# A change to a kernel

A Trainium2 kernel in Tile. Each change is traced through the code before it is run; then its result is given, and at the end why.

## The inputs

From the reference program:

~~~python
D_MODEL = 2048
BATCH = 1
SEQ = 128
DEPTH = 2
DEC_BATCH = 1
DEC_SEQ = 256
PAST_LEN = 128
GRID_W = 64
HEAD_DIM = 128
ROPE_QUARTER = HEAD_DIM // 4
ROPE_THETA = 10000.0
NORM_EPS = 1e-6
Q_BLOCK = 128
A_HEADS = 8
A_DK = 128
A_DV = 128
A_CHUNK = 32
A_W = A_HEADS * A_DV
B_HEADS = 8
B_KV_HEADS = 2
B_GROUP = B_HEADS // B_KV_HEADS
B_W = B_HEADS * HEAD_DIM
C_HEADS = 16
C_KV_HEADS = 4
C_GROUP = C_HEADS // C_KV_HEADS
C_W = C_HEADS * HEAD_DIM
WINDOW = 128
L0_SIZES = (A_HEADS * A_DK, A_HEADS * A_DK, A_HEADS * A_DK, A_W, A_W,
            B_W, B_KV_HEADS * HEAD_DIM, B_KV_HEADS * HEAD_DIM, B_W)
L0_IN = 3 * A_HEADS * A_DK + 2 * A_W + 2 * B_W + 2 * B_KV_HEADS * HEAD_DIM
L1_SIZES = (C_W, C_KV_HEADS * HEAD_DIM, C_KV_HEADS * HEAD_DIM, C_W)
L1_IN = 2 * C_W + 2 * C_KV_HEADS * HEAD_DIM
kernel_name = "hybrid_hgrn2_axialgqa_swa_prefix_dit_step"
_drawn_inputs = setup_inputs
def setup_inputs(seed: int = 0) -> dict:
    key = jax.random.key(seed)
    ks = jax.random.split(key, 32)
    D = D_MODEL
    def nrm(k, shape, s):
        return jax.random.normal(k, shape, jnp.float32) * s
    return {
        "x_prompt": nrm(ks[0], (BATCH, SEQ, D), 1.0),
        "x_sample": nrm(ks[1], (DEC_BATCH, DEC_SEQ, D), 1.0),
        "state_l0_hgrn": nrm(ks[2], (DEC_BATCH, 2, A_HEADS, A_DK, A_DV), 0.5),
        "cache_l0_k": nrm(ks[3], (DEC_BATCH, PAST_LEN, B_KV_HEADS, HEAD_DIM), 1.0),
        "cache_l0_v": nrm(ks[4], (DEC_BATCH, PAST_LEN, B_KV_HEADS, HEAD_DIM), 1.0),
        "cache_l1_k": nrm(ks[5], (DEC_BATCH, PAST_LEN, C_KV_HEADS, HEAD_DIM), 1.0),
        "cache_l1_v": nrm(ks[6], (DEC_BATCH, PAST_LEN, C_KV_HEADS, HEAD_DIM), 1.0),
        "c": nrm(ks[7], (DEC_BATCH, D), 1.0),
        "c_ctx": nrm(ks[8], (D,), 1.0),
        "lb_gamma": nrm(ks[9], (DEPTH + 1, 2, A_HEADS * A_DK), 0.1),
        "l0_norm": 1.0 + nrm(ks[10], (D,), 0.1),
        "l0_w_mod": nrm(ks[11], (D, 3 * D), D ** -0.5),
        "l0_b_mod": nrm(ks[12], (3 * D,), 0.02),
        "l0_w_in": nrm(ks[13], (D, L0_IN), D ** -0.5),
        "l0_w_out": nrm(ks[14], (A_W + B_W, D), (A_W + B_W) ** -0.5),
        "l0_a_onorm": 1.0 + nrm(ks[15], (A_DV,), 0.1),
        "l0_b_qnorm": 1.0 + nrm(ks[16], (HEAD_DIM,), 0.1),
        "l0_b_knorm": 1.0 + nrm(ks[17], (HEAD_DIM,), 0.1),
        "l1_norm": 1.0 + nrm(ks[18], (D,), 0.1),
        "l1_w_mod": nrm(ks[19], (D, 3 * D), D ** -0.5),
        "l1_b_mod": nrm(ks[20], (3 * D,), 0.02),
        "l1_w_in": nrm(ks[21], (D, L1_IN), D ** -0.5),
        "l1_w_out": nrm(ks[22], (C_W, D), C_W ** -0.5),
        "l1_c_qnorm": 1.0 + nrm(ks[23], (HEAD_DIM,), 0.1),
        "l1_c_knorm": 1.0 + nrm(ks[24], (HEAD_DIM,), 0.1),
        "l1_c_sink": nrm(ks[25], (C_HEADS,), 0.5),
    }
def setup_inputs(seed=0):
    import zlib
    import numpy as np
    out = dict(_drawn_inputs(seed))
    spreads = {}
    factors = {'state_l0_hgrn': 22.838,
     'cache_l0_k': 3.755,
     'cache_l0_v': 3.163,
     'l0_b_qnorm': 8.0,
     'l1_c_qnorm': 8.0,
     'l1_c_sink': 8.0}
    for name, (base, spread) in spreads.items():
        noise = np.random.default_rng([zlib.crc32(name.encode()), seed]).standard_normal(out[name].shape)
        drawn = base * np.exp(spread * noise) if base else spread * noise
        out[name] = jnp.asarray(drawn.astype(out[name].dtype))
    for name, factor in factors.items():
        out[name] = (out[name] * factor).astype(out[name].dtype)
    return out
~~~

## The kernel

This version passes the check below. Parts that the changes do not touch are left out, as marked.

~~~python
from contextlib import ExitStack
import concourse.bass as bass
import concourse.tile as tile
from concourse import mybir
from concourse._compat import with_exitstack
F32 = mybir.dt.float32
F32R = mybir.dt.float32r
U8 = mybir.dt.uint8
AF = mybir.ActivationFunctionType
ALU = mybir.AluOpType
AX = mybir.AxisListType
P = 128
D = 2048
KT = D // P
T = 384
EPS = 1e-6
NEG = -1e30
BOOST = 100000
RATE = 1.2
RATE0 = 0.6
RAWB = 4
HIB = 3
LOB = 2
T2B = 2
LAG = 2
PB = 2
SRAW = 3
RATE1 = 0.9
WEIGHT = 0.2
RATE2 = 0.6
RATE3 = 0.6
MRAWB = 2
START = ((0, 1), (1, 3), (3, 6), (6, 10), (10, 16))
C_ID, C_ONE, C_SCAN, C_SEL, C_ALL = 0, 128, 256, 640, 646
C_COS, C_SIN, C_ALL2 = 0, 256, 512
@with_exitstack
def trunk_kernel(ctx: ExitStack, tc: tile.TileContext, I, O):
    nc = tc.nc
    PSUM = bass.MemoryType.PSUM
    cpool = ctx.enter_context(tc.tile_pool(name="cpool", bufs=1))
    wpool = ctx.enter_context(tc.tile_pool(name="wpool", bufs=1))
    hpool = ctx.enter_context(tc.tile_pool(name="hpool", bufs=1))
    tpool = ctx.enter_context(tc.tile_pool(name="tpool", bufs=1))
    mpool = ctx.enter_context(tc.tile_pool(name="mpool", bufs=1))
    st_ctx = ctx.enter_context(ExitStack())
    spool = st_ctx.enter_context(tc.tile_pool(name="spool", bufs=1))
    psm = ctx.enter_context(tc.tile_pool(name="psm", bufs=4, space=PSUM))
    psx = ctx.enter_context(tc.tile_pool(name="psx", bufs=4, space=PSUM))
    uid = [0]
    def nm(s):
        uid[0] += 1
        return f"{s}_{uid[0]}"
    def px():
        return psx.tile([P, 512], F32, tag="px", name=nm("px"))
    def t6(tag, dt=F32):
        return tpool.tile([P, 1536], dt, tag=f"t{tag}", name=nm(f"t{tag}"))
    def small(n, tag="sm", bufs=3):
        return mpool.tile([P, n], F32, tag=f"{tag}{n}", name=nm(tag), bufs=bufs)
    queue, due, pace = [], [], [0.0, 0.0]
    def later(n, f):
        while len(due) <= n:
            due.append([])
        due[n].append(f)
    def step():
        if due:
            for f in due.pop(0):
                f()
        while queue:
            try:
                pace[0] -= WEIGHT * (next(queue[0]) or 0)
                return
            except StopIteration:
                queue.pop(0)
    def drain():
        while queue or due:
            step()
    ct = cpool.tile([P, C_ALL], F32, name="ct")
    nc.sync.dma_start(ct, I["consts"])
    ident = ct[:, C_ID:C_ID + P]
    ones = ct[:, C_ONE:C_ONE + P]
    one1 = ct[:, C_ONE:C_ONE + 1]
    scanm = ct[:, C_SCAN:C_SCAN + T]
    sel, sel4 = ct[:, C_SEL:C_SEL + 2], ct[:, C_SEL + 2:C_SEL + 6]
    nhalf = cpool.tile([P, 48], F32, name="nhalf")
    nc.vector.memset(nhalf, -0.5)
    def load_x(tag, g, eng):
        t = t6(tag).rearrange("p (b c) -> p b c", b=3)
        cs = slice(g * 512, (g + 1) * 512)
        eng.dma_start(t[:, 0, :], I["x_prompt"][0, :, cs])
        eng.dma_start(t[:, 1:3, :], I["x_sample"][0, :, cs].rearrange("(b p) c -> p b c", p=P))
        return t
    xs = [load_x("ABCD"[g], g, nc.sync) for g in range(4)]
    rowc = spool.tile([P, P], F32, name="rowc")
    rowa = spool.tile([P, P], F32, name="rowa")
    nc.scalar.dma_start(rowc[0:16, :], I["c_ctx"].rearrange("(k p) -> k p", p=P))
    nc.scalar.dma_start(rowc[16:32, :], I["c"][0].rearrange("(k p) -> k p", p=P))
    for l in range(2):
        nc.scalar.dma_start(rowa[64 * l:64 * l + 16, :], I[f"l{l}_norm"].rearrange("(k p) -> k p", p=P))
        nc.scalar.dma_start(rowa[64 * l + 16:64 * l + 64, :], I[f"l{l}_b_mod"].rearrange("(k p) -> k p", p=P))
    par = cpool.tile([P, 256], F32, name="par")
    def turn_rows(rows, n, c0):
        pt = px()
        nc.tensor.transpose(pt[:, 0:n], rows[0:n, :], ident[0:n, 0:n])
        nc.vector.tensor_copy(par[:, c0:c0 + n], pt[:, 0:n])
    gcol = [par[:, 128 + 64 * l:128 + 64 * l + 16] for l in range(2)]
    bcol = [par[:, 128 + 64 * l + 16:128 + 64 * l + 64] for l in range(2)]
    turn_rows(rowc, 32, 0)
    cs32 = spool.tile([P, KT * 32], F32, name="cs32").rearrange("p (k c) -> p k c", k=KT)
    nc.vector.memset(cs32, 0.0)
    th = small(32)
    nc.scalar.activation(th, par[:, 0:32], AF.Tanh, scale=0.5)
    nc.vector.scalar_tensor_tensor(out=th, in0=th, scalar=1.0, in1=par[:, 0:32], op0=ALU.add, op1=ALU.mult)
    csil = cpool.tile([P, KT, 2], F32, name="csil")
    thv = th.rearrange("p (c k) -> p k c", c=2)
    nc.vector.tensor_scalar(out=csil, in0=thv, scalar1=0.5, scalar2=None, op0=ALU.mult)
    nc.vector.tensor_copy(cs32[:, :, 0:2], csil)
    mk = cpool.tile([P, 4 * P], U8, name="mk")
    m_ge, m_le, m_gt, m_lt = (mk[:, i * P:(i + 1) * P] for i in range(4))
    lb = cpool.tile([P, 16], F32, name="lb")
    onh = cpool.tile([P, 1], F32, name="onh")
    nsink = cpool.tile([P, 16], F32, name="nsink")
    sink = cpool.tile([P, 16], F32, name="sink")
    def load_params():
        mkf = mpool.tile([P, 512], F32, tag="t2", bufs=T2B, name="mkf")
        nc.gpsimd.dma_start(mkf, I["masks"])
        nc.vector.tensor_copy(mk, mkf)
        rowb = spool.tile([P, P], F32, name="rowb")
# ... lines 128 to 133 left out
        lbe = spool.tile([P, 3, 16], F32, name="lbe")
# ... lines 135 to 146 left out
    def swap(out, a, b):
        for i in range(2):
            nc.vector.tensor_tensor(out=out[..., i, :], in0=a[..., 1 - i, :], in1=b[..., i, :], op=ALU.mult)
    def quart(ap):
        return ap.rearrange("p (a two q) -> p a two q", two=2, q=32)
    def rope_tables(w, cosb, sinb):
        wb = apool.tile([P, P], F32, tag=f"wb_{w[-5:]}", name=nm("wb"))
        nc.gpsimd.dma_start(wb, I[w].partition_broadcast(P))
        cw = apool.tile([P, 2, P], F32, tag=f"cw_{w[-5:]}", name=nm("cw"))
        sw = apool.tile([P, 2, P], F32, tag=f"sw_{w[-5:]}", name=nm("sw"))
        for b in range(2):
            nc.vector.tensor_tensor(out=cw[:, b], in0=cosb[:, b], in1=wb, op=ALU.mult)
            swap(quart(sw[:, b]), quart(wb), quart(sinb[:, b]))
        return wb, cw, sw
    modc = [cpool.tile([P, 48, 2], F32, name=f"modc{l}") for l in range(2)]
    acol = [cpool.tile([P, KT, 2], F32, name=f"acol{l}") for l in range(2)]
    def w_view(w, k0, nk, c0, n=512):
        return w[k0 * P:(k0 + nk) * P, c0:c0 + n].rearrange("(k p) c -> p k c", p=P)
    def mod_cols(l, k0, nk, cp):
        like = (lambda a: a.rearrange("p (h b) c -> p h b c", h=2)) if len(cp.shape) == 4 else (lambda a: a)
        nc.vector.tensor_tensor(
            out=like(modc[l][:, k0:k0 + nk, :]), in0=cp,
            in1=like(bcol[l][:, k0:k0 + nk].unsqueeze(2).broadcast_to([P, nk, 2])), op=ALU.add)
        if KT <= k0 < 2 * KT:
            q = slice(k0 - KT, k0 - KT + nk)
            nc.vector.scalar_tensor_tensor(
                out=acol[l][:, q, :], in0=modc[l][:, k0:k0 + nk, :], scalar=1.0,
                in1=gcol[l][:, q].unsqueeze(2).broadcast_to([P, nk, 2]), op0=ALU.add, op1=ALU.mult)
    csil_g = [csil, csil]
    def mod_acc(l, c0):
        acc = mpool.tile([P, 2, 1024], F32, tag="acc", name=nm("acc"))
        cs = csil_g[l] if c0 >= 2 * D else csil
        for kt in range(KT):
            raw = wpool.tile([P, 1024], F32, tag="mraw", bufs=MRAWB, name=nm("mraw"))
            nc.sync.dma_start(raw, I[f"l{l}_w_mod"][kt * P:kt * P + P, c0:c0 + 1024])
            for c in range(2):
                s = cs[:, kt, c:c + 1]
                if kt == 0:
                    nc.vector.tensor_scalar(out=acc[:, c], in0=raw, scalar1=s, scalar2=None, op0=ALU.mult)
                else:
                    nc.vector.scalar_tensor_tensor(out=acc[:, c], in0=raw, scalar=s, in1=acc[:, c],
                                                   op0=ALU.mult, op1=ALU.add)
            yield
        return acc
    def mod_part(l, k0):
        acc = yield from mod_acc(l, k0 * P)
        ps = px()
        for j in range(4):
            nc.tensor.matmul(ps[32 * j:32 * j + 32, :], lhsT=ones[:, 0:32],
                             rhs=acc[:, j % 2, 512 * (j // 2):512 * (j // 2) + 512], start=True, stop=True)
        ev = mpool.tile([P, 512], F32, tag="t2", bufs=T2B, name=nm("ev"))
        nc.scalar.copy(ev, ps)
        yield
        cp = px()
        for b in range(4):
            nc.tensor.matmul(cp[:, 4 * b:4 * b + 4], lhsT=ev[:, b * P:b * P + P], rhs=sel4, start=True, stop=True)
        mod_cols(l, k0, 8, cp[:, 0:16].rearrange("p (b h c) -> p h b c", b=4, h=2))
        yield
    gates = {}
    def mod_gates(l, g0, tags, ready):
        acc = yield from mod_acc(l, 2 * D + 512 * g0)
        while not ready[0]:
            yield
        for i in range(2):
            bb = mpool.tile([P, 512], F32, tag="t2", bufs=T2B, name=nm("bb"))
            c0 = 2 * D + 512 * (g0 + i)
            nc.gpsimd.dma_start(bb, I[f"l{l}_b_mod"][c0:c0 + 512].partition_broadcast(P))
            gb = t6(tags[i])[:, 0:1024].rearrange("p (c n) -> p c n", c=2)
            for c in range(2):
                ps = px()
                nc.tensor.matmul(ps, lhsT=ones, rhs=acc[:, c, 512 * i:512 * i + 512], start=True, stop=True)
                nc.vector.tensor_tensor(out=gb[:, c], in0=ps, in1=bb, op=ALU.add)
            gates[l, g0 + i] = gb
        yield
    mods, rows, now = [], [], []
    def unit():
        while now or rows or mods:
            if not now:
                now.append((rows or mods).pop(0))
            try:
                next(now[0])
                return
            except StopIteration:
                now.pop()
    def pump():
        pace[0] += pace[1]
        while pace[0] >= 1.0:
            unit()
            pace[0] -= 1.0
    def finish(key):
        while key not in gates:
            unit()
    def finish_mods():
        while mods or now:
            unit()
    def w_piece(pool, tag, bufs, w, kt, nk, c0, n):
        raw = pool.tile([P, nk, n], F32, tag=tag, bufs=bufs, name=nm("raw"))
        nc.sync.dma_start(raw, w_view(w, kt, nk, c0, n))
        hi = wpool.tile([P, nk, n], F32R, tag="whi", bufs=HIB, name=nm("whi"))
        nc.scalar.copy(hi, raw)
        lo = wpool.tile([P, nk, n], F32R, tag="wlo", bufs=LOB, name=nm("wlo"))
        nc.vector.tensor_tensor(out=lo, in0=raw, in1=hi.bitcast(F32), op=ALU.subtract)
        return hi, lo
    def group(w, c0, hq, fm, after=None, n=512):
        nt = 4 if fm else 3
        nk = 1024 // n
        ps = [psm.tile([P, 512], F32, tag="mm", name=nm("mm"))[:, 0:T if fm else n] for _ in range(nt)]
        for kt in range(0, KT, nk):
            hh, hl = hq[kt // 4]
            with tc.high_priority(BOOST):
                hi, lo = w_piece(wpool, "raw", RAWB, w, kt, nk, c0, n)
            for c in range(nt):
                cs = slice(c * P, c * P + P)
                for k in range(nk):
                    kq = kt % 4 + k
                    if fm:
                        ops = ((hi[:, k, cs], hh[:, kq]), (hi[:, k, cs], hl[:, kq]), (lo[:, k, cs], hh[:, kq]))
                    else:
                        ops = ((hh[:, kq, cs], hi[:, k]), (hh[:, kq, cs], lo[:, k]), (hl[:, kq, cs], hi[:, k]))
                    for i, (a, b) in enumerate(ops):
# ... lines 267 to 272 left out
        return ps
    def group_a(w, c0, hq, after=None):
        return group(w, c0, hq, True, after)
    def group_b(w, c0, hq, n=512):
        return group(w, c0, hq, False, n=n)
    def hq_tiles(q):
        return [hpool.tile([P, 4, T], F32R, tag=f"h{s}{q}", name=nm(f"h{s}{q}")) for s in ("h", "l")]
    def sum_sq(ss, x, g):
        for b in range(3):
            junk = mpool.tile([P, 512], F32, tag="t2", bufs=T2B, name=nm("junk"))
            nc.scalar.activation(junk[:, 0:x.shape[2]], x[:, b, :], AF.Square, accum_out=ss[:, b, g:g + 1])
    def turn_x(x, xt, copy):
        for k in range(xt.shape[1]):
            ps = px()
            for b in range(3):
                nc.tensor.transpose(ps[:, b * P:b * P + P], x[:, b, k * P:k * P + P], ident)
            copy(xt[:, k, :], ps[:, 0:T])
    def rpow(out, ss, n, eps):
        nc.vector.tensor_scalar(out=out, in0=ss, scalar1=1.0 / n, scalar2=eps, op0=ALU.mult, op1=ALU.add)
        nc.gpsimd.tensor_tensor(out=out, in0=out, in1=nhalf[:, 0:out.shape[1]], op=ALU.pow)
    def rstd_row(ss, rb=None):
        r = mpool.tile([P, 32], F32, tag="r", name=nm("r"))[:, 0:3]
        nc.vector.tensor_reduce(out=r, in_=ss, axis=AX.X, op=ALU.add)
        rpow(r, r, D, EPS)
        dg = mpool.tile([P, 3, P], F32, tag="t2", bufs=T2B, name=nm("dg"))
        for b in range(3):
            nc.vector.tensor_scalar(out=dg[:, b], in0=ident, scalar1=r[:, b:b + 1], scalar2=None, op0=ALU.mult)
        ps = px()
# ... lines 301 to 305 left out
    CT = ((0, slice(0, P)), (1, slice(P, T)))
    def modulate(l, q, xt, rb, hq=None, parts=((0, 4),)):
        hh, hl = hq_tiles(q) if hq is None else hq
        for k0, k1 in parts:
# ... lines 310 to 319 left out
    def modulate_quick(l, q, xt, rb):
        hh, hl = hq_tiles(q)
        for k in range(4):
            kt = 4 * q + k
            for c, s in CT:
                a, b = acol[l][:, kt, c:c + 1], modc[l][:, kt, c:c + 1]
                nc.vector.scalar_tensor_tensor(out=xt[:, k, s], in0=xt[:, k, s], scalar=a, in1=rb[:, s],
                                               op0=ALU.mult, op1=ALU.mult)
                nc.scalar.activation(hh[:, k, s], xt[:, k, s], AF.Identity, bias=b)
                nc.vector.scalar_tensor_tensor(out=hl[:, k, s], in0=xt[:, k, s], scalar=b,
                                               in1=hh[:, k, s].bitcast(F32), op0=ALU.add, op1=ALU.subtract)
        return hh, hl
    def split(dst, k, src, scale=None):
        hi, lo = dst[0][:, k], dst[1][:, k]
        if scale is None:
            nc.scalar.copy(hi, src)
            nc.vector.tensor_tensor(out=lo, in0=src, in1=hi.bitcast(F32), op=ALU.subtract)
        else:
            nc.scalar.activation(hi, src, AF.Copy, scale=scale)
            nc.vector.scalar_tensor_tensor(out=lo, in0=src, scalar=scale, in1=hi.bitcast(F32), op0=ALU.mult,
                                           op1=ALU.subtract)
    RS = 1.0 / P
    def k_prep(l, kv, kh, vv, tabs, pool, ck, cv):
        wb, cw, sw = tabs
        n = kh * P
        ss = small(3 * kh)
        for b in range(3):
            for h in range(kh):
                junk = mpool.tile([P, 512], F32, tag="t2", bufs=T2B, name=nm("junk"))
                nc.scalar.activation(junk[:, 0:P], kv[:, b, h * P:h * P + P], AF.Square,
                                     accum_out=ss[:, b * kh + h:b * kh + h + 1])
        rpow(ss, ss, P, EPS)
        kc = pool.tile([P, 768], F32, tag="p", bufs=PB, name=nm("ck"))
        nc.gpsimd.dma_start(kc[:, 0:n], ck[0].rearrange("s h d -> s (h d)"))
        for b in range(3):
            k3 = kv[:, b, 0:n].rearrange("p (h d) -> p h d", d=P)
            rb = ss[:, b * kh:(b + 1) * kh].unsqueeze(2).broadcast_to([P, kh, P])
            if b == 0:
                nc.vector.tensor_tensor(out=k3, in0=k3, in1=rb, op=ALU.mult)
                nc.vector.tensor_tensor(out=k3, in0=k3, in1=wb.unsqueeze(1).broadcast_to([P, kh, P]), op=ALU.mult)
            else:
                rope(kv[:, b, 0:n], kh, cw[:, b - 1], sw[:, b - 1])
                nc.vector.tensor_tensor(out=k3, in0=k3, in1=rb, op=ALU.mult)
            yield 0.8 * kh
        nc.gpsimd.dma_start(O[f"k{l}"][0].rearrange("s h d -> s (h d)"), kv[:, 0, 0:n])
        nc.gpsimd.dma_start(O[f"v{l}"][0].rearrange("s h d -> s (h d)"), vv[:, 0, :])
        kT = pool.tile([P, 4, 512], F32, tag="kT", name=nm("kT"))
        for h in range(kh):
            ps = px()
            for i, src in enumerate((kv[:, 1, :], kv[:, 2, :], kc, kv[:, 0, :])):
                nc.tensor.transpose(ps[:, i * P:i * P + P], src[:, h * P:h * P + P], ident)
            nc.scalar.copy(kT[:, h], ps)
        vc = pool.tile([P, 512], F32, tag="cv", name=nm("cv"))
        nc.gpsimd.dma_start(vc[:, 0:n], cv[0].rearrange("s h d -> s (h d)"))
        vs = [vv[:, 1, :], vv[:, 2, :], vc, vv[:, 0, :]]
        return kT, vs
    def rope(x, nh, cw, sw):
        x3 = x.rearrange("p (h d) -> p h d", d=P)
        t2 = mpool.tile([P, 512], F32, tag="t2", bufs=T2B, name=nm("t2"))
        xv = x.rearrange("p (h a two q) -> p h a two q", h=nh, two=2, q=32)
        tv = t2[:, 0:nh * P].rearrange("p (h a two q) -> p h a two q", h=nh, two=2, q=32)
        sv = sw.rearrange("p (a two q) -> p a two q", two=2, q=32).unsqueeze(1).broadcast_to([P, nh, 2, 2, 32])
        for i in range(2):
            nc.vector.tensor_tensor(out=tv[:, :, :, i, :], in0=xv[:, :, :, 1 - i, :], in1=sv[:, :, :, i, :], op=ALU.mult)
        nc.vector.tensor_tensor(out=x3, in0=x3, in1=cw.unsqueeze(1).broadcast_to([P, nh, P]), op=ALU.mult)
        nc.vector.tensor_tensor(out=x, in0=x, in1=t2[:, 0:nh * P], op=ALU.add)
    def q_prep(qr, tabs, tag):
        wb, cw, sw = tabs
        rs = small(12, "rs", 4)
        for b in range(3):
            for h in range(4):
                junk = mpool.tile([P, 512], F32, tag="t2", bufs=T2B, name=nm("junk"))
                nc.scalar.activation(junk[:, 0:P], qr[:, b, h * P:h * P + P], AF.Square,
                                     accum_out=rs[:, 4 * b + h:4 * b + h + 1])
        rpow(rs, rs, 1.0, P * EPS)
        nrs = small(12, "nrs", 4)
        nc.vector.tensor_scalar(out=nrs, in0=rs, scalar1=-1.0, scalar2=None, op0=ALU.mult)
        q3 = qr[:, 0, :].rearrange("p (h d) -> p h d", d=P)
        nc.vector.tensor_tensor(out=q3, in0=q3, in1=wb.unsqueeze(1).broadcast_to([P, 4, P]), op=ALU.mult)
        for b in (1, 2):
            rope(qr[:, b, :], 4, cw[:, b - 1], sw[:, b - 1])
            yield 2.6
        qT = t6(tag).rearrange("p (b c) -> p b c", b=3)
        for b in range(3):
            ps = px()
            for h in range(4):
                nc.tensor.transpose(ps[:, h * P:h * P + P], qr[:, b, h * P:h * P + P], ident)
            nc.scalar.copy(qT[:, b], ps)
        return qT, rs, nrs
    def attend(l, g, units, qT, rs, nrs, kT, vs, oT, pool, pttags):
        def scores(b, hs, ptt):
            n = P if b == 0 else T
            nh = len(hs)
            i = 4 * b + hs[0]
            p = pool.tile([P, 768], F32, tag="p", bufs=PB, name=nm("p"))[:, 0:nh * n].rearrange("p (h k) -> p h k", h=nh)
            mx, nb, sm = (small(nh, t, 4) for t in ("mx", "nb", "sum"))
            ss = []
            if b == 0:
                s = px()
                for j, h in enumerate(hs):
                    nc.tensor.matmul(s[:, j * P:j * P + P], lhsT=qT[:, b, h * P:h * P + P],
                                     rhs=kT[:, g, 3 * P:4 * P], start=True, stop=True)
                    ss.append(s[:, j * P:j * P + P])
                nc.vector.tensor_reduce(out=mx, in_=s.rearrange("p (h k) -> p h k", h=4), axis=AX.X, op=ALU.max)
            else:
                for j, h in enumerate(hs):
                    s = px()
                    nc.tensor.matmul(s[:, 0:n], lhsT=qT[:, b, h * P:h * P + P], rhs=kT[:, g, 0:n], start=True, stop=True)
                    if l == 1:
                        nc.vector.copy_predicated(s[:, P:2 * P] if b == 1 else s[:, 0:P], m_gt if b == 1 else m_lt, neg)
                    nc.vector.tensor_reduce(out=mx[:, j:j + 1], in_=s[:, 0:n], axis=AX.X, op=ALU.max)
                    ss.append(s[:, 0:n])
            nc.vector.tensor_tensor(out=nb, in0=mx, in1=nrs[:, i:i + nh], op=ALU.mult)
            if l == 1:
                sk = slice(4 * g + hs[0], 4 * g + hs[0] + nh)
                nc.vector.tensor_tensor(out=nb, in0=nb, in1=nsink[:, sk], op=ALU.min)
            for j in range(nh):
                nc.scalar.activation(p[:, j], ss[j], AF.Exp, bias=nb[:, j:j + 1], scale=rs[:, i + j:i + j + 1],
                                     accum_out=sm[:, j:j + 1])
            if l == 1:
                nc.vector.tensor_tensor(out=nb, in0=nb, in1=sink[:, sk], op=ALU.add)
                nc.scalar.activation(nb, nb, AF.Exp)
                nc.vector.tensor_tensor(out=sm, in0=sm, in1=nb, op=ALU.add)
            nc.vector.tensor_scalar(out=sm, in0=sm, scalar1=2.0, scalar2=None, op0=ALU.mult)
            nc.vector.reciprocal(sm, sm)
            for j in range(nh):
                nc.scalar.activation(p[:, j], p[:, j], AF.Copy, scale=sm[:, j:j + 1])
            later(LAG, lambda: turn(b, hs, p, ptt))
            if hs[-1] == 3:
                later(LAG + 1, lambda: values(b, ptt))
        def turn(b, hs, p, ptt):
            if b == 0:
                pp = px()
                for j in range(4):
                    nc.tensor.transpose(pp[:, j * P:j * P + P], p[:, j], ident)
                nc.scalar.copy(ptt[:, 0], pp)
                return
            for j, h in enumerate(hs):
                pp = px()
                for k in range(3):
                    nc.tensor.transpose(pp[:, k * P:k * P + P], p[:, j, k * P:k * P + P], ident)
                nc.scalar.copy(ptt[:, :, h * P:h * P + P], pp[:, 0:T].rearrange("p (k c) -> p k c", c=P))
        def values(b, ptt):
            ks = (3,) if b == 0 else (0, 1, 2)
            o = px()
            for j, kb in enumerate(ks):
                nc.tensor.matmul(o, lhsT=vs[kb][:, g * P:g * P + P], rhs=ptt[:, j], start=(j == 0), stop=(j == len(ks) - 1))
            nc.scalar.copy(oT[:, :, b * P:b * P + P], o.rearrange("p (h t) -> p h t", h=4))
        for b in units:
            ptt = t6(pttags[b % 2]).rearrange("p (k c) -> p k c", k=3)
            for hs in ((0, 1, 2, 3),) if b == 0 else ((0, 1), (2, 3)):
                scores(b, hs, ptt)
                yield 1.5
    def gate_fm(ps, out):
      with tc.high_priority(BOOST):
        nc.scalar.activation(out, ps, AF.Tanh, scale=0.5)
        nc.vector.scalar_tensor_tensor(out=out, in0=out, scalar=1.0, in1=ps, op0=ALU.add, op1=ALU.mult)
    ss0 = mpool.tile([P, 3, 4], F32, tag="ssx", name="ss0")
    xT = []
    for g in range(4):
        x = xs[g]
        sum_sq(ss0, x, g)
        xt = t6("EFGH"[g]).rearrange("p (k t) -> p k t", k=4)
        turn_x(x, xt, nc.vector.tensor_copy)
        xT.append(xt)
        if g == 2:
            turn_rows(rowa, P, 128)
    rb0 = rstd_row(ss0, spool.tile([P, T], F32, name="rb0"))
    W0 = I["l0_w_in"]
    vt = [None, None]
    def fm_tile(tag):
        return t6(tag).rearrange("p (h t) -> p h t", t=T)
    def tm_tile(tag):
        return t6(tag).rearrange("p (b c) -> p b c", b=3)
    h0 = [hq_tiles(q) for q in range(4)]
    lf = [[fm_tile("AB"[g]) for g in range(2)], [fm_tile("CD"[g]) for g in range(2)]]
    qs = [fm_tile("KL"[g]) for g in range(2)]
    first = [(lf[0][0], 1024), (lf[1][0], 2048), (lf[0][1], 1536), (lf[1][1], 2560), (qs[0], 0), (qs[1], 512)]
    def pairs(k0, k1):
        out = []
        while k0 < k1:
            out.append((k0, min(2, k1 - k0, 4 - k0 % 4)))
            k0 += out[-1][1]
        return out
    def start_group(acc, c0, k0, k1, copy):
        ps = [psm.tile([P, 512], F32, tag="mm", name=nm("mm")) for _ in range(4)]
        for kt, n in pairs(k0, k1):
            hi, lo = w_piece(spool, "sraw", SRAW, W0, kt, n, c0, 512)
            hh, hl = h0[kt // 4]
            for c in range(4):
                for k in range(n):
                    kq = kt % 4 + k
                    wh, wl = hi[:, k, c * P:c * P + P], lo[:, k, c * P:c * P + P]
                    nc.tensor.matmul(ps[c][:, 0:T], lhsT=wh, rhs=hh[:, kq], start=(kt + k == k0), stop=False)
                    nc.tensor.matmul(ps[c][:, 0:T], lhsT=wh, rhs=hl[:, kq], start=False, stop=False)
                    nc.tensor.matmul(ps[c][:, 0:T], lhsT=wl, rhs=hh[:, kq], start=False, stop=(kt + k == k1 - 1))
            yield
# ... lines 517 to 521 left out
    def start_mod(k0, k1):
        for k, nk in pairs(k0, k1):
            n, k8 = nk * P, 8 // nk
            ps = px()
            for part in range(2):
                for i in range(2 * nk):
                    raw = wpool.tile([P, k8, n], F32, tag="raw", bufs=RAWB, name=nm("mraw"))
# ... lines 529 to 535 left out
            ev = mpool.tile([P, 512], F32, tag="t2", bufs=T2B, name=nm("ev"))
# ... lines 537 to 545 left out
    def start_products(k0, k1):
        for acc, c0 in first:
            yield from start_group(acc, c0, k0, k1, k0 == 0)
# ... lines 549 to 551 left out
    for _ in start_mod(*phases[0]):
# ... lines 553 to 560 left out
        for j, _ in enumerate(start_products(k0, k1)):
# ... lines 562 to 565 left out
        for _ in nxt:
# ... lines 567 to 569 left out
    def evict_tm(ps, t):
        with tc.high_priority(BOOST):
            for b in range(3):
                nc.scalar.copy(t[:, b], ps[b])
    st_ctx.close()
    hg_ctx = ctx.enter_context(ExitStack())
    gpool = hg_ctx.enter_context(tc.tile_pool(name="hgpool", bufs=1))
    attz = [gpool.tile([P, 3, P], F32, name=f"attz{d}") for d in range(2)]
    for d in range(2):
        nc.vector.memset(attz[d], 0.0)
    sso = cpool.tile([P, 2, 3, 4], F32, name="sso")
# ... lines 581 to 598 left out
    def hgrn_heads(g):
        for h in range(4):
            hd = 4 * g + h
            s0 = gpool.tile([P, 2, P], F32, tag="s0", bufs=2, name=nm("s0"))
# ... lines 603 to 612 left out
    def hgrn_decay(g, h, d):
        fs, sc = (0, 1) if d == 0 else (1, 0)
        hg = gpool.tile([P, 3, T], F32, tag="hg", bufs=2, name=nm("hg"))
# ... lines 616 to 642 left out
        Q128 = gpool.tile([P, 2, P], F32, tag="q128", bufs=3, name=nm("q128"))
# ... lines 644 to 646 left out
        def mulb(out, a, f, n):
            nc.vector.tensor_tensor(out=out, in0=a, in1=f.broadcast_to([P, n, 64]), op=ALU.mult)
        kb = slice(0, 2) if d == 0 else slice(0, 3, 2)
# ... lines 650 to 658 left out
    def hgrn_att(g, h, dirs, hold):
# ... lines 660 to 674 left out
        hold["att"] = att = gpool.tile([P, 3, P], F32, tag="att", name=nm("att"))
        nc.vector.tensor_tensor(out=att, in0=attz[0], in1=attz[1], op=ALU.add)
        hold["k4t"] = k4t = gpool.tile([P, 4, P], F32, tag="k4t", name=nm("k4t"))
        nc.scalar.copy(k4t.rearrange("p i s -> p (i s)"), kt_ps)
    def hgrn_state(g, h, dirs, hold, s0):
        hc = slice(h * P, h * P + P)
# ... lines 681 to 684 left out
        so = gpool.tile([P, 2, P], F32, tag="so", name=nm("so"))
        nc.scalar.copy(so, uv[:, :, 0])
        nc.gpsimd.dma_start(O["state"][0, :, 4 * g + h].rearrange("s k v -> k s v"), so)
        hold["s1"] = s1 = gpool.tile([P, 2, P], F32, tag="s1", name=nm("s1"))
# ... lines 689 to 691 left out
    def hgrn_out(g, h, dirs, hold, s0):
        hc = slice(h * P, h * P + P)
        att, s1 = hold["att"], hold["s1"]
        o = px()
        for b in range(3):
            bs = slice(b * P, b * P + P)
            nc.tensor.matmul(o[:, bs], lhsT=att[:, b], rhs=vt[g][:, b, hc], start=True, stop=(b == 0))
            if b:
                f = b - 1
                nc.tensor.matmul(o[:, bs], lhsT=dirs[f][5][:, f], rhs=s0[:, f], start=False, stop=False)
                nc.tensor.matmul(o[:, bs], lhsT=dirs[1 - f][5][:, f], rhs=s1[:, 1 - f], start=False, stop=True)
        for b in range(3):
            junk = mpool.tile([P, 512], F32, tag="t2", bufs=T2B, name=nm("junk"))
            nc.scalar.activation(junk[:, 0:P], o[:, b * P:b * P + P], AF.Square, accum_out=sso[:, g, b, h:h + 1])
        nc.scalar.copy(vt[g][:, :, hc], o[:, 0:T].rearrange("p (b v) -> p b v", b=3))
    pace[1] = RATE
    queue.append(hgrn_prep(0))
    for g in range(2):
        vt[g] = tm_tile("GH"[g])
        evict_tm(group_b(W0, 3072 + 512 * g, h0), vt[g])
        queue.append(hgrn_heads(g))
        if g == 0:
            queue.append(hgrn_prep(1))
    qr = []
    for g in range(2):
        qr.append(tm_tile("FM"[g]))
        evict_tm(group_b(W0, 5120 + 512 * g, h0), qr[g])
    kv0 = tm_tile("E")
    evict_tm(group_b(W0, 6144, h0), kv0)
    drain()
    hg_ctx.close()
    apool = ctx.enter_context(tc.tile_pool(name="apool", bufs=1))
    neg = apool.tile([P, P], F32, name="neg")
    nc.vector.memset(neg, NEG)
    def tables(l, q, k, tag):
        ct2 = t6(tag)[:, 0:512]
        nc.gpsimd.dma_start(ct2, I["consts2"])
        cosb = ct2[:, 0:256].rearrange("p (b d) -> p b d", b=2)
        sinb = ct2[:, 256:512].rearrange("p (b d) -> p b d", b=2)
        return rope_tables(q, cosb, sinb), rope_tables(k, cosb, sinb)
    oA, oB = [vt[0], vt[1]], [fm_tile("AB"[g]) for g in range(2)]
    def attention0():
        tabq, tabk = tables(0, "l0_b_qnorm", "l0_b_knorm", "K")
        yield 2.5
        kT, vs = yield from k_prep(0, kv0, 2, kv0[:, :, 256:512], tabk, apool, I["cache_l0_k"], I["cache_l0_v"])
        yield
        for g in range(2):
            qT, rs, nrs = yield from q_prep(qr[g], tabq, "KL"[g])
            yield
            yield from attend(0, g, (0, 1, 2), qT, rs, nrs, kT, vs, oB[g], apool, "CD")
    queue.append(attention0())
    o0 = [None] * 4
    def norm_oA(g):
        r = small(12)
        rpow(r, sso[:, g].rearrange("p b h -> p (b h)"), P, EPS)
        o4 = oA[g].rearrange("p b (h v) -> p (b h) v", h=4)
        nc.vector.tensor_tensor(out=o4, in0=o4, in1=r.unsqueeze(2).broadcast_to([P, 12, P]), op=ALU.mult)
    for g in range(2):
        norm_oA(g)
        ps = group_b(W0, 4096 + 512 * g, h0)
        G = tm_tile("FM"[g])
# ... lines 753 to 755 left out
    def turn_oA(g):
        o0[g] = hq_tiles(g)
        for h in range(4):
            ps = px()
            for b in range(3):
                nc.tensor.transpose(ps[:, b * P:b * P + P], oA[g][:, b, h * P:h * P + P], ident)
            split(o0[g], h, ps[:, 0:T], onh)
    def split_all(dst, src):
        for h in range(4):
            split(dst, h, src[:, h])
    def gate_heads(ps, o):
        gs = []
        for h in range(4):
            G = mpool.tile([P, 512], F32, tag="t2", bufs=T2B, name=nm("gt"))[:, 0:T]
            gate_fm(ps[h][:, 0:T], G)
            nc.vector.tensor_tensor(out=o[:, h], in0=o[:, h], in1=G, op=ALU.mult)
    def after0(q):
        if q < 2:
            turn_oA(q)
        if q == 2:
            o0[2] = hq_tiles(2)
            split_all(o0[2], oB[0])
    gate_heads(group_a(W0, 6656, h0), oB[0])
    drain()
    ready0 = [True]
    rows.append(mod_gates(0, 0, "KL", ready0))
    pace[1] = RATE1
    gate_heads(group_a(W0, 7168, h0, after0), oB[1])
# ... lines 784 to 786 left out
    ss1 = mpool.tile([P, 3, 5], F32, tag="ssy", name="ss1")
    yT = [fm_tile("EFGH"[g]) for g in range(4)]
    COLS = [(512 * g, 512) for g in range(3)] + [(1536, 256), (1792, 256)]
    for i, (c0, n) in enumerate(COLS):
# ... lines 791 to 793 left out
        ps = group_b(I["l0_w_out"], c0, o0, n)
        finish((0, g))
        gb = gates[0, g]
        if g == 0:
            rows.append(mod_gates(0, 2, "KM", ready0))
        if o == 0:
            y4 = tm_tile("AB"[g % 2])
        y, xo = y4[:, :, o:o + n], x[:, :, o:o + n]
        with tc.high_priority(BOOST):
            for b in range(3):
                nc.vector.tensor_tensor(out=y[:, b], in0=ps[b], in1=gb[:, min(b, 1), o:o + n], op=ALU.mult)
        with tc.high_priority(BOOST if i == 4 else 0):
            for b in range(3):
                nc.vector.tensor_tensor(out=y[:, b], in0=y[:, b], in1=xo[:, b], op=ALU.add)
            sum_sq(ss1, y, i)
        nc.gpsimd.dma_start(y1d[:, c0:c0 + n].rearrange("(b p) c -> p b c", p=P), y)
        yt = yT[g][:, o // P:(o + n) // P]
        if i < 4:
            later(0, lambda y=y, yt=yt: turn_x(y, yt, nc.scalar.copy))
        else:
            with tc.high_priority(BOOST):
                turn_x(y, yt, nc.vector.tensor_copy)
    finish_mods()
    h1 = []
    def next_h1(q):
        with tc.high_priority(BOOST):
            h1.append(modulate(1, q, yT[q], rb1, None, ((0, 2), (2, 4))))
    with tc.high_priority(BOOST):
        rb1 = rstd_row(ss1)
        h1.append(modulate_quick(1, 0, yT[0], rb1))
    next_h1(1)
    csil_g[1] = mpool.tile([P, KT, 2], F32, tag="r", name="csil1")
    nc.vector.tensor_copy(csil_g[1], csil)
    W1 = I["l1_w_in"]
    pace[1] = RATE2
    tabq, tabk = tables(1, "l1_c_qnorm", "l1_c_knorm", "K")
    k1 = tm_tile("A")
    evict_tm(group(W1, 2048, h1, False, lambda q: next_h1(q + 2) if q < 2 else None), k1)
    v1 = tm_tile("M")
    evict_tm(group_b(W1, 2560, h1), v1)
    oC = [fm_tile("EFGH"[g]) for g in range(4)]
    kv1 = {}
    ready1 = [False]
    def prep1():
        kv1["k"], kv1["v"] = yield from k_prep(1, k1, 4, v1, tabk, apool, I["cache_l1_k"], I["cache_l1_v"])
        rows.append(mod_gates(1, 0, "AB", ready1))
        yield
    def attention1(g, qr):
        qT, rs, nrs = yield from q_prep(qr, tabq, "D")
        yield
        yield from attend(1, g, (0, 1, 2), qT, rs, nrs, kv1["k"], kv1["v"], oC[g], apool, "KL")
    queue.append(prep1())
    for g in range(4):
        qr = tm_tile("BC"[g % 2])
        evict_tm(group_b(W1, 512 * g, h1), qr)
        queue.append(attention1(g, qr))
    o1 = [None] * 4
    def after1(q):
        if q < 3:
            o1[q] = hq_tiles(q)
            split_all(o1[q], oC[q])
    for g in range(4):
        if g == 3:
            drain()
            ready1[0] = True
            rows.append(mod_gates(1, 2, "CK", ready1))
            pace[1] = RATE3
        gate_heads(group_a(W1, 3072 + 512 * g, h1, after1 if g == 3 else None), oC[g])
    o1[3] = hq_tiles(3)
    split_all(o1[3], oC[3])
    for c0, n in COLS:
        g, o = c0 // 512, c0 % 512
        if o == 0:
            y4 = tm_tile("DL"[g % 2])
            nc.gpsimd.dma_start(y4, y1d[:, c0:c0 + 512].rearrange("(b p) c -> p b c", p=P))
        ps = group_b(I["l1_w_out"], c0, o1, n)
        finish((1, g))
        gb = gates[1, g]
        for b in range(3):
            y = y4[:, b, o:o + n]
            t = mpool.tile([P, 512], F32, tag="t2", bufs=T2B, name=nm("t2"))[:, 0:n]
            nc.vector.tensor_tensor(out=t, in0=ps[b], in1=gb[:, min(b, 1), o:o + n], op=ALU.mult)
            nc.vector.tensor_tensor(out=y, in0=y, in1=t, op=ALU.add)
            cs = slice(c0, c0 + n)
            dst = O["y_prompt"][0, :, cs] if b == 0 else O["y_sample"][0, (b - 1) * P:b * P, cs]
            nc.sync.dma_start(dst, y)
_INS = ['x_prompt', 'x_sample', 'state_l0_hgrn', 'cache_l0_k', 'cache_l0_v', 'cache_l1_k', 'cache_l1_v', 'c', 'c_ctx',
        'lb_gamma', 'l0_norm', 'l0_w_mod', 'l0_b_mod', 'l0_w_in', 'l0_w_out', 'l0_a_onorm', 'l0_b_qnorm', 'l0_b_knorm',
        'l1_norm', 'l1_w_mod', 'l1_b_mod', 'l1_w_in', 'l1_w_out', 'l1_c_qnorm', 'l1_c_knorm', 'l1_c_sink']
_OUTS = [("y_prompt", (1, 128, 2048)), ("y_sample", (1, 256, 2048)), ("state", (1, 2, 8, 128, 128)),
         ("k0", (1, 128, 2, 128)), ("v0", (1, 128, 2, 128)), ("k1", (1, 128, 4, 128)), ("v1", (1, 128, 4, 128))]
def _constants():
# ... lines 886 to 888 left out
    t[:, C_ONE:C_ONE + P] = 1.0
    t2 = np.zeros((P, C_ALL2), np.float32)
    t[:, C_SCAN:C_SCAN + T] = (np.arange(T) % 64 != 0).astype(np.float32)
    for c in range(2):
# ... lines 893 to 906 left out
def _program(shapes):
    import concourse.bacc as _bacc
    nc = _bacc.Bacc("TRN2", target_bir_lowering=False, num_devices=1)
    I = {n: nc.dram_tensor(f"in_{n}_dram", s, d, kind="ExternalInput").ap() for n, (s, d) in shapes.items()}
    O = {n: nc.dram_tensor(f"out_{i}_dram", s, F32, kind="ExternalOutput").ap() for i, (n, s) in enumerate(_OUTS)}
    with tile.TileContext(nc) as tc:
        trunk_kernel(tc, I, O)
    return nc
def kernel(**inputs):
    import numpy as _np
    from concourse.bass_utils import run_bass_kernel_spmd as _run
    consts, consts2, masks = _constants()
    arrays = {f"in_{n}_dram": _np.ascontiguousarray(inputs[n]) for n in _INS}
    arrays["in_consts_dram"], arrays["in_consts2_dram"], arrays["in_masks_dram"] = consts, consts2, masks
    shapes = {n[3:-5]: (a.shape, mybir.dt.from_np(a.dtype)) for n, a in arrays.items()}
    r = _run(_program(shapes), [arrays], core_ids=[0])
    return tuple(r.results[0][f"out_{i}_dram"] for i in range(len(_OUTS)))
~~~

## The check

Each version is built for the chip and then run in the instruction-level simulator with its race detector on. The run must end, and the outputs must be finite and agree with the reference within bounds. A version can fail by a data race, a semaphore race, a deadlock, NaN or inf, wrong values, a read of memory that it has not written, or a refusal by the build. The simulator fills memory that was never written with NaN and refuses most reads of bytes that still belong to an earlier tile. Tile gives a tile its slot at its first write; tiles of one tag take their slots in the order in which the code first writes them, while other ready work may be reordered; a deadlock over slots is found when the kernel is built.

## Change 1, to the kernel above

~~~diff
--- before.py
+++ after.py
@@ -78,6 +78,8 @@
     nc.sync.dma_start(ct, I["consts"])
     ident = ct[:, C_ID:C_ID + P]
     ones = ct[:, C_ONE:C_ONE + P]
+    ones_r = cpool.tile([P, P], F32R, name="ones_r")
+    nc.vector.tensor_copy(ones_r, ones)
     one1 = ct[:, C_ONE:C_ONE + 1]
     scanm = ct[:, C_SCAN:C_SCAN + T]
     sel, sel4 = ct[:, C_SEL:C_SEL + 2], ct[:, C_SEL + 2:C_SEL + 6]
@@ -208,14 +210,20 @@
         while not ready[0]:
             yield
         for i in range(2):
-            bb = mpool.tile([P, 512], F32, tag="t2", bufs=T2B, name=nm("bb"))
             c0 = 2 * D + 512 * (g0 + i)
-            nc.gpsimd.dma_start(bb, I[f"l{l}_b_mod"][c0:c0 + 512].partition_broadcast(P))
             gb = t6(tags[i])[:, 0:1024].rearrange("p (c n) -> p c n", c=2)
             for c in range(2):
+                nc.gpsimd.dma_start(gb[:, c], I[f"l{l}_b_mod"][c0:c0 + 512].partition_broadcast(P))
+            for c in range(2):
                 ps = px()
-                nc.tensor.matmul(ps, lhsT=ones, rhs=acc[:, c, 512 * i:512 * i + 512], start=True, stop=True)
-                nc.vector.tensor_tensor(out=gb[:, c], in0=ps, in1=bb, op=ALU.add)
+                a = acc[:, c, 512 * i:512 * i + 512]
+                hi = mpool.tile([P, 512], F32R, tag="t2", bufs=T2B, name=nm("ahi"))
+                nc.scalar.copy(hi, a)
+                lo = mpool.tile([P, 512], F32R, tag="t2", bufs=T2B, name=nm("alo"))
+                nc.vector.tensor_tensor(out=lo, in0=a, in1=hi.bitcast(F32), op=ALU.subtract)
+                nc.tensor.matmul(ps, lhsT=ones_r, rhs=hi, start=True, stop=False)
+                nc.tensor.matmul(ps, lhsT=ones_r, rhs=lo, start=False, stop=True)
+                nc.vector.tensor_tensor(out=gb[:, c], in0=ps, in1=gb[:, c], op=ALU.add)
             gates[l, g0 + i] = gb
         yield
     mods, rows, now = [], [], []
@@ -383,7 +391,7 @@
             nc.vector.tensor_tensor(out=tv[:, :, :, i, :], in0=xv[:, :, :, 1 - i, :], in1=sv[:, :, :, i, :], op=ALU.mult)
         nc.vector.tensor_tensor(out=x3, in0=x3, in1=cw.unsqueeze(1).broadcast_to([P, nh, P]), op=ALU.mult)
         nc.vector.tensor_tensor(out=x, in0=x, in1=t2[:, 0:nh * P], op=ALU.add)
-    def q_prep(qr, tabs, tag):
+    def q_prep(qr, tabs, tag, pool=None):
         wb, cw, sw = tabs
         rs = small(12, "rs", 4)
         for b in range(3):
@@ -399,14 +407,24 @@
         for b in (1, 2):
             rope(qr[:, b, :], 4, cw[:, b - 1], sw[:, b - 1])
             yield 2.6
-        qT = t6(tag).rearrange("p (b c) -> p b c", b=3)
+        qT = t6(tag, F32 if pool is None else F32R).rearrange("p (b c) -> p b c", b=3)
+        hi, lo = [qT[:, b] for b in range(3)], None
+        if pool is not None:
+            hi = [pool.tile([P, 512], F32, tag="q0", name=nm("q0")), qT[:, 0], qT[:, 1]]
+            lo = [None, qT[:, 2], pool.tile([P, 512], F32R, tag="qlo", name=nm("qlo"))]
         for b in range(3):
             ps = px()
             for h in range(4):
                 nc.tensor.transpose(ps[:, h * P:h * P + P], qr[:, b, h * P:h * P + P], ident)
-            nc.scalar.copy(qT[:, b], ps)
-        return qT, rs, nrs
-    def attend(l, g, units, qT, rs, nrs, kT, vs, oT, pool, pttags):
+            nc.scalar.copy(hi[b], ps)
+            if lo is not None and b:
+                nc.vector.tensor_tensor(out=lo[b], in0=ps, in1=hi[b].bitcast(F32), op=ALU.subtract)
+        return hi, lo, rs, nrs
+    def products(out, terms):
+        ops = [o for ah, al, bh, bl in terms for o in ((ah, bh), (ah, bl), (al, bh))]
+        for i, (a, b) in enumerate(ops):
+            nc.tensor.matmul(out, lhsT=a, rhs=b, start=(i == 0), stop=(i == len(ops) - 1))
+    def attend(l, g, units, qT, rs, nrs, kT, vs, oT, pool, pttags, low=None):
         def scores(b, hs, ptt):
             n = P if b == 0 else T
             nh = len(hs)
@@ -417,14 +435,18 @@
             if b == 0:
                 s = px()
                 for j, h in enumerate(hs):
-                    nc.tensor.matmul(s[:, j * P:j * P + P], lhsT=qT[:, b, h * P:h * P + P],
+                    nc.tensor.matmul(s[:, j * P:j * P + P], lhsT=qT[0][:, h * P:h * P + P],
                                      rhs=kT[:, g, 3 * P:4 * P], start=True, stop=True)
                     ss.append(s[:, j * P:j * P + P])
                 nc.vector.tensor_reduce(out=mx, in_=s.rearrange("p (h k) -> p h k", h=4), axis=AX.X, op=ALU.max)
             else:
                 for j, h in enumerate(hs):
                     s = px()
-                    nc.tensor.matmul(s[:, 0:n], lhsT=qT[:, b, h * P:h * P + P], rhs=kT[:, g, 0:n], start=True, stop=True)
+                    hc = slice(h * P, h * P + P)
+                    if low is None:
+                        nc.tensor.matmul(s[:, 0:n], lhsT=qT[b][:, hc], rhs=kT[:, g, 0:n], start=True, stop=True)
+                    else:
+                        products(s[:, 0:n], ((qT[b][:, hc], low["q"][b][:, hc], low["k"][:, 0], low["k"][:, 1]),))
                     if l == 1:
                         nc.vector.copy_predicated(s[:, P:2 * P] if b == 1 else s[:, 0:P], m_gt if b == 1 else m_lt, neg)
                     nc.vector.tensor_reduce(out=mx[:, j:j + 1], in_=s[:, 0:n], axis=AX.X, op=ALU.max)
@@ -452,21 +474,34 @@
                 pp = px()
                 for j in range(4):
                     nc.tensor.transpose(pp[:, j * P:j * P + P], p[:, j], ident)
-                nc.scalar.copy(ptt[:, 0], pp)
+                nc.scalar.copy(ptt[0][:, 0], pp)
                 return
             for j, h in enumerate(hs):
                 pp = px()
                 for k in range(3):
                     nc.tensor.transpose(pp[:, k * P:k * P + P], p[:, j, k * P:k * P + P], ident)
-                nc.scalar.copy(ptt[:, :, h * P:h * P + P], pp[:, 0:T].rearrange("p (k c) -> p k c", c=P))
+                pv = pp[:, 0:T].rearrange("p (k c) -> p k c", c=P)
+                hi = ptt[0][:, :, h * P:h * P + P]
+                nc.scalar.copy(hi, pv)
+                if low is not None:
+                    nc.vector.tensor_tensor(out=ptt[1][:, :, h * P:h * P + P], in0=pv, in1=hi.bitcast(F32),
+                                            op=ALU.subtract)
         def values(b, ptt):
-            ks = (3,) if b == 0 else (0, 1, 2)
+            gc = slice(g * P, g * P + P)
             o = px()
-            for j, kb in enumerate(ks):
-                nc.tensor.matmul(o, lhsT=vs[kb][:, g * P:g * P + P], rhs=ptt[:, j], start=(j == 0), stop=(j == len(ks) - 1))
+            if b and low is not None:
+                products(o, [(low["v"][0][:, j, gc], low["v"][1][:, j, gc], ptt[0][:, j], ptt[1][:, j])
+                             for j in range(3)])
+            else:
+                ks = (3,) if b == 0 else (0, 1, 2)
+                for j, kb in enumerate(ks):
+                    nc.tensor.matmul(o, lhsT=vs[kb][:, gc], rhs=ptt[0][:, j], start=(j == 0), stop=(j == len(ks) - 1))
             nc.scalar.copy(oT[:, :, b * P:b * P + P], o.rearrange("p (h t) -> p h t", h=4))
         for b in units:
-            ptt = t6(pttags[b % 2]).rearrange("p (k c) -> p k c", k=3)
+            if low is None:
+                ptt = (t6(pttags[b % 2]).rearrange("p (k c) -> p k c", k=3),)
+            else:
+                ptt = [t6(t, F32R if b else F32).rearrange("p (k c) -> p k c", k=3) for t in pttags[0:2 if b else 1]]
             for hs in ((0, 1, 2, 3),) if b == 0 else ((0, 1), (2, 3)):
                 scores(b, hs, ptt)
                 yield 1.5
@@ -736,7 +771,7 @@
         kT, vs = yield from k_prep(0, kv0, 2, kv0[:, :, 256:512], tabk, apool, I["cache_l0_k"], I["cache_l0_v"])
         yield
         for g in range(2):
-            qT, rs, nrs = yield from q_prep(qr[g], tabq, "KL"[g])
+            qT, _, rs, nrs = yield from q_prep(qr[g], tabq, "KL"[g])
             yield
             yield from attend(0, g, (0, 1, 2), qT, rs, nrs, kT, vs, oB[g], apool, "CD")
     queue.append(attention0())
@@ -838,13 +873,24 @@
         kv1["k"], kv1["v"] = yield from k_prep(1, k1, 4, v1, tabk, apool, I["cache_l1_k"], I["cache_l1_v"])
         rows.append(mod_gates(1, 0, "AB", ready1))
         yield
+        kv1["vs"] = vh, vl = [t6(t, F32R).rearrange("p (b c) -> p b c", b=3) for t in "AC"]
+        for j in range(3):
+            v = kv1["v"][j]
+            nc.scalar.copy(vh[:, j], v)
+            nc.vector.tensor_tensor(out=vl[:, j], in0=v, in1=vh[:, j].bitcast(F32), op=ALU.subtract)
+        yield 1.8
     def attention1(g, qr):
-        qT, rs, nrs = yield from q_prep(qr, tabq, "D")
-        yield
-        yield from attend(1, g, (0, 1, 2), qT, rs, nrs, kv1["k"], kv1["v"], oC[g], apool, "KL")
+        qT, qlo, rs, nrs = yield from q_prep(qr, tabq, "D", apool)
+        khl = apool.tile([P, 2, T], F32R, tag="khl", name=nm("khl"))
+        k = kv1["k"][:, g, 0:T]
+        nc.scalar.copy(khl[:, 0], k)
+        nc.vector.tensor_tensor(out=khl[:, 1], in0=k, in1=khl[:, 0].bitcast(F32), op=ALU.subtract)
+        yield 1.7
+        low = {"q": qlo, "k": khl, "v": kv1["vs"]}
+        yield from attend(1, g, (0, 1, 2), qT, rs, nrs, kv1["k"], kv1["v"], oC[g], apool, "KL", low)
     queue.append(prep1())
     for g in range(4):
-        qr = tm_tile("BC"[g % 2])
+        qr = tm_tile("B")
         evict_tm(group_b(W1, 512 * g, h1), qr)
         queue.append(attention1(g, qr))
     o1 = [None] * 4
~~~

### Trace

1. Hunks in order.
- `ones_r`: a [P,P] F32R tile in `cpool` (512 B), filled by VectorE from `ones`.
- `mod_gates`: `bb` goes. The bias DMA writes `gb[:, c]` directly. Each `acc` slice is split into F32R `hi`/`lo` on tag `t2`, two matmuls fill `ps`, and the add is in place.
- `q_prep`: optional `pool`; the `qT` slot becomes F32R, plus new tags `q0` and `qlo`.
- `products`: a chain of F32R matmuls.
- `attend`: optional `low`; `ptt` becomes a tuple or list; tags K and L together for b>0.
- `attention0`: unpacks four results.
- `prep1`: `vh`, `vl` on tags tA and tC. `attention1`: `khl` in `apool`. `qr` uses only tB.

2. `ones_r`: `nc.vector.tensor_copy(ones_r, ones)` reads `ct`, written just above by `nc.sync.dma_start(ct, I["consts"])`; `_constants` sets `t[:, C_ONE:C_ONE + P] = 1.0`. The name is bound before any generator runs, and 1.0 loses nothing in F32R.

3. `mod_gates` writes. For (1,0), `tags` is "AB". DMAs fill `gb[:, 0]` and `gb[:, 1]`, then the add uses `in0=ps, in1=gb[:, c], out=gb[:, c]`. Input and output coincide exactly, and only one input is in PSUM, so the Trainium skill's PSUM rule on two PSUM inputs is not touched. Every byte of `in1` was written by the DMA of the same c.

4. Could `t2` with two slots deadlock here? Per c: `hi` takes a slot, `lo` the other, both matmuls read them, and both free. The `i` loop contains no yield, so all accessors are emitted together, before any later `t2` tile. `px` is first written after both. An earlier `px` holder that needs `t2`, such as `ps` to `ev` in `mod_part`, precedes these in code for both tags. No reversed pair appears.

5. Are the `gb` slots free? (0,0) on K, L is appended after `drain()`. (0,2) on K, M is appended at g=0; its writes come through later units, and `finish((0, g))` for g=1 is met only after the g=0 reads of K were emitted. (1,0) waits for `ready1[0]`, set after `drain()`, when `vh` in tA and the last `qr` in tB have had all readers emitted. (1,2) uses C and K after the same drain, so `vl` and `ptt` are finished.

6. PSUM accumulation: `ps` gets start=True/stop=False, then start=False/stop=True, on one tile and bank. `products` with one term gives three matmuls (i=0 start, i=2 stop); with three terms nine, i=0 start, i=8 stop. Every chain has the whole bank to itself.

7. `q_prep` with pool: `hi = [q0, qT[:, 0], qT[:, 1]]`, `lo = [None, qT[:, 2], qlo]`. Trip b=0 writes `q0` (F32) only. Trip b=1 copies to `qT[:, 0]` and subtracts into `qT[:, 2]`. Trip b=2 copies to `qT[:, 1]` and subtracts into `qlo`. There is no overlap. The b=0 scores use `qT[0]`, F32, against `kT`, F32; b>0 uses F32R on both sides. With pool None the list is plain `qT[:, b]` slices, which attention0 indexes as `qT[b][:, hc]`.

8. `khl`: [P,2,T] written from `kv1["k"][:, g, 0:T]`, column blocks 0 to 2, the same keys as before. `low["k"][:, 0]` is [P,384]. `kv1["vs"] = vh, vl = [...]` binds the list and unpacks it. Its tail runs before prep1 ends, and `queue[0]` is exhausted before attention1 starts.

9. Tag tA: `k1` held it. Its readers (transposes, the `O["k1"]` DMA) are all inside `k_prep`, emitted before `vh`. `v1` sits in tM and stays for `vs[3]`. tC is no longer taken by `qr`, so `vl` may keep it until the drain.

10. `ptt` timing. With scores(0) at step s, `later(2)` is popped at s+3, and values(0) at s+4. Scores b=1 at s+1 and s+2 give turns at s+4 and s+5, values(1) at s+6; the first b=2 turn is at s+6. At s+4 the list holds values(0) before turn(1), as it was appended earlier; at s+6 values(1) precedes turn(2). So K and L change hands in code order, with one slot each. `p` has two slots: scores at s+2 wait on turn(0) at s+3, which needs K and a `px`; two `px` are held by those scores, leaving two. No cycle closes.

11. Single tB for `qr`: does evict of `qr` g+1 come before the readers of g? The `step()` calls lie in the left-out lines of `group`. At one per kt pair there are 8 per group. prep1 has 5 yields, fitting group 0; attention1 has 2+1+5=8, and the third `next` emits the last reads of `qr`. Group 1 therefore finishes q_prep(0) before evicting `qr` 1, and the following groups keep pace. A slower rate would leave `gate_heads(..., oB[0])` ahead of its writers in layer 0 (about 16 steps in three groups), so about 8 is plausible. Even a late reader would be ready work that needs neither tB nor `mm`.

12. In `turn`, ACT and VectorE read one `pp` bank; the subtraction depends on `hi`, so the two are ordered. Likewise in `q_prep`.

13. Space in bytes, late phase, from printed lines. tpool 11×6144=67584; hpool 8×6144=49152; wpool 16384+8192+12288+8192=45056; cpool about 6304; mpool about 14496; apool 512+5120+8192+2048+6144+2048+2048+3072=29184. The sum is 211776. The Trainium skill's SBUF page gives about 208 KiB usable, leaving about 1,000 by the printed lines. The storage of `rb1` is in left-out lines of `rstd_row`; a fresh 1536-byte tag would overflow, a reused one would not. The earlier hgrn phase grows only 512, and its total cannot be formed. This is undecided, not a finding.

14. Values: hi·hi, hi·lo, lo·hi is the scheme already used in `group`; only lo·lo is dropped, including under the factor-8 q norm. The order of key blocks 0,1,2 in `vs` and `ptt` matches.

15. Weighing: no race, stale read or cycle follows from the printed lines. The riskiest new access is the reuse of K and L for both halves of `ptt`, closed by the `later(LAG + 1, ...)` order. The remaining doubt is the narrow space margin, then the `qr` slot. The forecast is a pass.

Verdict before the run: it passes the check (chance of passing: 77 in 100).

### Result

The version passed the check.

## Why change 1 passed

A near version deadlocked:

~~~text
DeadlockException: Deadlock detected!
Tile acc_1196_6583 (needed by I-6586, InstTensorScalarPtr from kernel.py::187) is waiting for a slot of tag 'acc' of pool 'mpool' (bufs=1); all of that tag's slots are held by acc_1075_5912.
Tile mraw_1205_6640 (needed by I-6641, InstDMACopy from kernel.py::183) is waiting for a slot of tag 'mraw' of pool 'wpool' (bufs=2); all of that tag's slots are held by mraw_1197_6584, mraw_1201_6612.
Tile tD_1290_7100 (needed by I-7101, InstDMACopy from kernel.py::91) is waiting for a slot of tag 'tD' of pool 'tpool' (bufs=1); all of that tag's slots are held by tD_1185_6533.
[cut]
~~~

From that version to this one (the hunks that bear on the fault; 9 others are left out):

~~~diff
--- before.py
+++ after.py
@@ -211,17 +211,18 @@
             yield
         for i in range(2):
-            bb = mpool.tile([P, 512], F32, tag="t2", bufs=T2B, name=nm("bb"))
             c0 = 2 * D + 512 * (g0 + i)
-            nc.gpsimd.dma_start(bb, I[f"l{l}_b_mod"][c0:c0 + 512].partition_broadcast(P))
             gb = t6(tags[i])[:, 0:1024].rearrange("p (c n) -> p c n", c=2)
+            for c in range(2):
+                nc.gpsimd.dma_start(gb[:, c], I[f"l{l}_b_mod"][c0:c0 + 512].partition_broadcast(P))
             for c in range(2):
                 ps = px()
                 a = acc[:, c, 512 * i:512 * i + 512]
-                hi, lo = (mpool.tile([P, 512], F32R, tag="t2", bufs=T2B, name=nm("hl")) for _ in range(2))
+                hi = mpool.tile([P, 512], F32R, tag="t2", bufs=T2B, name=nm("ahi"))
                 nc.scalar.copy(hi, a)
+                lo = mpool.tile([P, 512], F32R, tag="t2", bufs=T2B, name=nm("alo"))
                 nc.vector.tensor_tensor(out=lo, in0=a, in1=hi.bitcast(F32), op=ALU.subtract)
                 nc.tensor.matmul(ps, lhsT=ones_r, rhs=hi, start=True, stop=False)
                 nc.tensor.matmul(ps, lhsT=ones_r, rhs=lo, start=False, stop=True)
-                nc.vector.tensor_tensor(out=gb[:, c], in0=ps, in1=bb, op=ALU.add)
+                nc.vector.tensor_tensor(out=gb[:, c], in0=ps, in1=gb[:, c], op=ALU.add)
             gates[l, g0 + i] = gb
         yield
~~~

The risky place is `mod_gates`, where the split adds two tiles on tag `t2`, which has `T2B = 2` slots. In the printed code only `hi` and `lo` are live together. Both are freed by their two matmuls, and the bias is DMA'd into `gb[:, c]` and added in place there, so it takes no `t2` slot.

The near version kept `bb` on `t2`, live until the add of c=1. `bb` and `hi` then fill both slots and `lo` has none. `hi` is freed only after the subtraction that writes `lo`, and `bb` only after an add that needs that product. That cycle is certain by count.

The printed message does not name `t2`. It shows `acc` (bufs=1) held by acc_1075_5912 while acc_1196_6583 waits, which fits a `mod_gates` that never finishes reading its `acc`. The `mraw` wait likely follows from it, and the `tD` one may; the naming of `t2` is likely in the cut part.

The deciding rule is that a tile keeps its slot until its last access, read or write, has finished, so three live tiles cannot share two slots. It comes from the code's counts and the stated slot rule. In the kernel before the change `bb` was alone on `t2` there, with no split beside it.

On a chip. No chip run of this version is shown, and a pass in the simulator leaves that open.

The trace in hindsight. The forecast was right. Step 4 decided it: it counted `hi` and `lo` against the two `t2` slots, with step 1 noting that `bb` goes. It did not say that a third live tile would have closed the cycle.

The sums of step 13 recount to 211776, leaving about 1,000 by the printed lines, before what the left-out lines add. Step 13 left the storage of `rb1` open in the left-out lines of `rstd_row`, and step 11 guessed the `step()` rate inside `group`; the pass settles both for this version: it fits, and single tB does not deadlock.

To carry over. When a change splits an operand into high and low tiles on a shared tag, count every tile of that tag live at once, including a bias held across the loop, against its bufs.
